# A change to a kernel

A Trainium2 kernel in Tile for eight cores. Each change is traced through the code before it is run; then its result is given, and at the end why.

## The inputs

From the reference program:

~~~python
D_MODEL = 1024
BATCH = 1
SEQ = 256
DEPTH = 2
GRID_W = 64
CTX_LEN = 256
N_MIXERS = 2
RET_HEADS = 4
RET_QK_DIM = D_MODEL // RET_HEADS
RET_V_DIM = 2 * D_MODEL // RET_HEADS
RET_CHUNK = 128
NAT_HEAD_DIM = 32
NAT_HEADS = D_MODEL // NAT_HEAD_DIM
NAT_WIN_ROWS = 8
NAT_WIN_COLS = 16
MLP_HIDDEN = 4 * D_MODEL
ROPE_BASE = 10000.0
LN_EPS = 1e-5
DN_ALPHA = (2.0 * DEPTH) ** 0.25
DN_BETA = (8.0 * DEPTH) ** -0.25
N_RET_LAYERS = (DEPTH + 1) // 2
N_NAT_LAYERS = DEPTH // 2
kernel_name = 'hybrid_retention_natten_dit'
_drawn_inputs = setup_float32
def setup_float32(seed: int = 0) -> dict:
    key = jax.random.key(0)
    ks = jax.random.split(key, 17)
    f32 = jnp.float32
    def nrm(k, shape, scale):
        return jax.random.normal(k, shape, f32) * scale
    qk_w = RET_HEADS * RET_QK_DIM
    v_w = RET_HEADS * RET_V_DIM
    base_decay = jnp.log(-jnp.log(1.0 - 2.0 ** (-5.0 - jnp.arange(RET_HEADS, dtype=f32))))
    return {
        'x': nrm(ks[0], (BATCH, SEQ, D_MODEL), 1.0),
        'c': nrm(ks[1], (BATCH, D_MODEL), 1.0),
        'ctx': nrm(ks[2], (BATCH, CTX_LEN, D_MODEL), 1.0),
        'c_ctx': nrm(ks[3], (D_MODEL,), 1.0),
        'ada_w': nrm(ks[4], (DEPTH, D_MODEL, 6 * D_MODEL), 0.5 * D_MODEL ** -0.5),
        'ada_b': nrm(ks[5], (DEPTH, 6 * D_MODEL), 0.02),
        'ret_w_in': nrm(ks[6], (N_RET_LAYERS, D_MODEL, 2 * qk_w + 2 * v_w), D_MODEL ** -0.5),
        'ret_w_o': nrm(ks[7], (N_RET_LAYERS, v_w, D_MODEL), DN_BETA * v_w ** -0.5),
        'ret_decay': base_decay + nrm(ks[8], (N_RET_LAYERS, 2, RET_HEADS), 0.1),
        'nat_w_in': nrm(ks[9], (N_NAT_LAYERS, D_MODEL, 3 * D_MODEL), D_MODEL ** -0.5),
        'nat_w_o': nrm(ks[10], (N_NAT_LAYERS, D_MODEL, D_MODEL), DN_BETA * D_MODEL ** -0.5),
        'nat_rpb': nrm(ks[11], (N_NAT_LAYERS, NAT_HEADS, 2 * NAT_WIN_ROWS - 1, 2 * NAT_WIN_COLS - 1), 0.1),
        'mlp_w1': nrm(ks[12], (DEPTH, D_MODEL, MLP_HIDDEN), D_MODEL ** -0.5),
        'mlp_w2': nrm(ks[13], (DEPTH, MLP_HIDDEN, D_MODEL), DN_BETA * MLP_HIDDEN ** -0.5),
        'ln_g': 1.0 + nrm(ks[14], (DEPTH, 2, D_MODEL), 0.02),
        'ln_b': nrm(ks[15], (DEPTH, 2, D_MODEL), 0.02),
    }
def setup_float32(seed=0):
    import zlib
    import numpy as np
    out = dict(_drawn_inputs(seed))
    spreads = {}
    factors = {'ada_b': 3.274, 'nat_rpb': 64.0}
    for name, (base, spread) in spreads.items():
        noise = np.random.default_rng([zlib.crc32(name.encode()), seed]).standard_normal(out[name].shape)
        drawn = base * np.exp(spread * noise) if base else spread * noise
        out[name] = jnp.asarray(drawn.astype(out[name].dtype))
    for name, factor in factors.items():
        out[name] = (out[name] * factor).astype(out[name].dtype)
    return out
def setup_inputs():
    return {k: jnp.asarray(v).astype(jnp.bfloat16) for k, v in setup_float32(0).items()}
~~~

## The kernel

This version passes the check below. Parts that the changes do not touch are left out, as marked.

~~~python
import numpy as np
import ml_dtypes
from concourse import mybir, bass
from concourse.libnrt import PhysicalAddress
BF = mybir.dt.bfloat16
F32 = mybir.dt.float32
ALU = mybir.AluOpType
ACT = mybir.ActivationFunctionType
AX = mybir.AxisListType
GROUPS = [list(range(8))]
ALPHA = (2.0 * 2) ** 0.25
EPS = 1e-5
# ... lines 13 to 23 left out
def _bf_consts():
    ident = np.eye(128, dtype=np.float32)
    se = np.zeros((128, 240), np.float32)
    sc = np.zeros((128, 176), np.float32)
# ... lines 28 to 30 left out
    flip = np.zeros((128, 128), np.float32)
    p_ = np.arange(128)
# ... lines 33 to 35 left out
    cs = np.clip(qc - 8, 0, 48)
    kc = np.arange(64)
    ok = (kc[None, :] >= cs[:, None]) & (kc[None, :] < cs[:, None] + 16)
    neg = np.where(ok, 0.0, -1e30)
    a_hi = float(np.float32(ALPHA).astype(ml_dtypes.bfloat16))
    out = [ident, se, sc, flip, neg, a_hi * ident, (ALPHA - a_hi) * ident]
    return np.concatenate(out, 1).astype(ml_dtypes.bfloat16)
def _f32_consts():
    p = np.arange(128)
# ... lines 45 to 51 stand in the diff
    r = (t // 64).astype(np.float32)[:, None] * inv
    c = (t % 64).astype(np.float32)[:, None] * inv
    half = (t >= 128).astype(np.float32)[:, None]
    return np.concatenate([np.cos(r), np.cos(c), np.sin(r), np.sin(c), half], 1).astype(np.float32)
def kernel(tc, ins, outs):
    import contextlib
    nc = tc.nc
    pid = nc.sync.partition_id()
# ... lines 60 to 66 left out
    pad_dram = nc.dram_tensor("rpb_pad", (64, 128), BF)
    with contextlib.ExitStack() as es:
        cst = es.enter_context(tc.sbuf_pool(name="cst", bufs=1))
        wts = es.enter_context(tc.sbuf_pool(name="wts", bufs=1))
        act = es.enter_context(tc.sbuf_pool(name="act", bufs=1))
        tmp = es.enter_context(tc.sbuf_pool(name="tmp", bufs=2))
# ... lines 73 to 75 left out
        def bank(shape, dt=F32, nm="bank"):
            return psp.tile(shape, dt, name=nm, tag="bank")
# ... lines 78 to 80 left out
        V, S_, P_, T_ = nc.vector, nc.scalar, nc.gpsimd, nc.tensor
        wz = cst.tile([128, 512], BF, name="wz")
        V.memset(wz[:], 0.0)
        wbank = wps.tile([128, 512], F32, name="wbank")
        def warm(n, cols=512):
            for _ in range(n):
                T_.matmul(wbank[:, 0:cols], lhsT=wz[:, 0:128], rhs=wz[:, 0:cols], start=True, stop=True)
        epsc = cst.tile([128, 1], F32, name="epsc")
        V.memset(epsc[:], EPS)
        pad = cst.tile([64, 128], BF, name="pad")
        V.memset(pad[:], 0.0)
        cvec = cst.tile([128, 2, 8], BF, name="cvec")
        S_.dma_start(out=cvec[:, 0], in_=ins["c"][0].rearrange("(p k) -> p k", p=128))
        S_.dma_start(out=cvec[:, 1], in_=ins["c_ctx"][:].rearrange("(p k) -> p k", p=128))
# ... lines 95 to 98 left out
        ab0a = cst.tile([128, 2], BF, name="ab0a")
        S_.dma_start(out=ab0a[:], in_=ins["ada_b"][0][bass.ds(pid_a * 256, 256)].rearrange("(b p) -> p b", p=128))
        cid = cst.tile([128, 128], BF, name="cid")
        S_.dma_start(out=cid[:], in_=bfc[:, 0:128])
        ident = cid[:]
        cb = cst.tile([128, 992], BF, name="cb")
# ... lines 105 to 110 left out
        wqk = wts.tile([128, 8, 2, 256], BF, name="wqk", tag="wqk")
        def load_wk(i):
            return nc.sync.dma_start(out=wqk[:, 4 * i:4 * i + 4, 1], in_=win[:, 4 * i:4 * i + 4, bass.ds(hh * 256 + 1024, 256)])
        load_wk(0)
        th = cst.tile([128, 2, 8], F32, name="th")
        S_.activation(th[:], cvec[:], ACT.Exp, scale=-1.0)
        V.tensor_scalar(out=th[:], in0=th[:], scalar1=1.0, scalar2=None, op0=ALU.add)
# ... lines 118 to 124 stand in the diff
        def ada_mm(w, nb):
            ps = bank([128, nb, 2], nm="ps_ada")
            for b in range(nb):
                for k in range(8):
                    T_.matmul(ps[:, b], lhsT=w[:, k, 128 * b:128 * b + 128], rhs=scv[:, k], start=(k == 0), stop=(k == 7))
            return ps
        def ada_send(ps, ab, nb, nm, st):
            mine = cst.tile([128, 2, nb], F32, name=f"mm{nm}")
            ev = V.tensor_tensor(out=mine[:], in0=ps[:].rearrange("p b v -> p v b"), in1=ab.unsqueeze(1).broadcast_to([128, 2, nb]), op=ALU.add)
            full = cst.tile([128, 2, 8, nb], F32, name=f"mf{nm}")
            with tc.collective(replica_groups=GROUPS, shared_outs=[full[:]], sems=1, stream=st) as cc:
                (r,) = cc.sems
                i = cc.remote_dma_broadcast_einops(full[:], mine[:], remote_sem=r, repeat="R p v b -> S p v R b")
                cc.wait_inc(r, i, acquire=[full[:]])
            return full[:].rearrange("p v r b -> p v (r b)"), ev
        warm(11)
        ps = ada_mm(aw0a, 2)
# ... lines 142 to 148 left out
        ij = cst.tile([64, 12, 2, 4, 16], BF, name="ij")
        for j in range(2):
            P_.tensor_copy(ij[:, :, j], ident[0:64, 0:48].rearrange("p (g c) -> p g c", c=4).unsqueeze(3).broadcast_to([64, 12, 4, 16]))
# ... lines 152 to 155 left out
        rope = cst.tile([128, 257], F32, name="rope")
        nc.sync.dma_start(out=rope[:], in_=ropec[bass.ds(jj * 128, 128), :])
        nc.sync.dma_start(out=fc[:, 0:132], in_=f32c[:, 0:132])
# ... lines 159 to 164 left out
        ab0b = cst.tile([128, 4], BF, name="ab0b")
        xT = act.tile([128, 2, 8, 128], BF, name="xT", tag="t4a")
        hT0 = act.tile([128, 2, 8, 128], BF, name="hT0", tag="t4b")
        for s in range(2):
            pt = bank([128, 8, 128], BF, nm="ps_xT")
            for k in range(8):
                T_.transpose(pt[:, k], xown[:, s, 128 * k:128 * k + 128], ident)
            if s == 0:
                V.tensor_copy(xT[:, s], pt[:])
            else:
                S_.copy(xT[:, s], pt[:])
            warm(2)
        nc.sync.dma_start(out=aw0b[:], in_=adw[0][:, :, bass.ds(pid * 512 + 2048, 512)])
        S_.dma_start(out=ab0b[:], in_=ins["ada_b"][0][bass.ds(pid_a * 512 + 2048, 512)].rearrange("(b p) -> p b", p=128))
        warm(4)
        op1 = cst.tile([128, 2, 8], F32, name="op1")
        V.tensor_scalar(out=op1[:], in0=mod0[:, :, 8:16], scalar1=1.0, scalar2=None, op0=ALU.add)
        for s in range(2):
            for k in range(8):
                if k not in (1, 4, 7):
                    V.tensor_scalar(out=hT0[:, s, k], in0=xT[:, s, k], scalar1=op1[:, s, k:k + 1], scalar2=mod0[:, s, k:k + 1], op0=ALU.mult, op1=ALU.add)
                else:
                    S_.activation(hT0[:, s, k], xT[:, s, k], ACT.Identity, scale=op1[:, s, k:k + 1], bias=mod0[:, s, k:k + 1])
        lam = cst.tile([128, 2], F32, name="lam")
        S_.activation(lam[:], dec[:], ACT.Exp)
        P_.tensor_scalar(out=lam[:], in0=lam[:], scalar1=-1.0, scalar2=None, op0=ALU.mult)
        lf, lb = lam[:, 0:1], lam[:, 1:2]
        sm = cst.tile([128, 12], F32, name="sm")
        P_.tensor_tensor(out=sm[:, 0:1], in0=lf, in1=J, op=ALU.mult)
        P_.tensor_scalar(out=sm[:, 1:2], in0=J, scalar1=-1.0, scalar2=1.0, op0=ALU.mult, op1=ALU.add)
        P_.tensor_tensor(out=sm[:, 1:2], in0=sm[:, 1:2], in1=lb, op=ALU.mult)
        P_.tensor_tensor(out=sm[:, 2:3], in0=sm[:, 0:1], in1=sm[:, 1:2], op=ALU.subtract)
        P_.tensor_tensor(out=sm[:, 3:4], in0=sm[:, 0:1], in1=sm[:, 1:2], op=ALU.add)
        P_.tensor_scalar(out=sm[:, 3:4], in0=sm[:, 3:4], scalar1=128.0, scalar2=None, op0=ALU.mult)
        P_.tensor_scalar(out=sm[:, 4:6], in0=lam[:], scalar1=256.0, scalar2=None, op0=ALU.mult)
        P_.tensor_scalar(out=sm[:, 6:7], in0=J, scalar1=256.0, scalar2=128.0, op0=ALU.mult, op1=ALU.add)
        P_.tensor_scalar(out=sm[:, 7:8], in0=J, scalar1=-256.0, scalar2=384.0, op0=ALU.mult, op1=ALU.add)
        P_.tensor_tensor(out=sm[:, 6:8], in0=sm[:, 6:8], in1=lam[:], op=ALU.mult)
        P_.tensor_scalar(out=sm[:, 8:9], in0=lb, scalar1=-1.0, scalar2=None, op0=ALU.mult)
# ... lines 204 to 208 left out
        P_.tensor_scalar(out=dpos, in0=diff, scalar1=0.0, scalar2=None, op0=ALU.max)
        P_.tensor_scalar(out=dneg, in0=diff, scalar1=0.0, scalar2=None, op0=ALU.min)
        def masks_act():
            S_.activation(e[0], dpos, ACT.Exp, scale=lf)
            S_.activation(e[1], dneg, ACT.Exp, scale=nlb)
            S_.activation(e[2], diff, ACT.Exp, scale=lf, bias=sm[:, 4:5])
            S_.activation(e[3], diff, ACT.Exp, scale=nlb, bias=sm[:, 5:6])
            S_.activation(e[4], diff, ACT.Exp, scale=lf, bias=sm[:, 6:7])
            S_.activation(e[5], diff, ACT.Exp, scale=nlb, bias=sm[:, 7:8])
            S_.activation(msk[:, 1, 0], diff, ACT.Exp, scale=sm[:, 2:3], bias=sm[:, 3:4])
        def masks_pool():
            P_.affine_select(out=e[0], in_=e[0], pattern=[[1, 128]], compare_op=ALU.is_ge, fill=0.0, base=0, channel_multiplier=-1)
            P_.affine_select(out=e[1], in_=e[1], pattern=[[-1, 128]], compare_op=ALU.is_ge, fill=0.0, base=0, channel_multiplier=1)
            P_.tensor_tensor(out=msk[:, 0, 0], in0=e[0], in1=e[1], op=ALU.add)
            P_.tensor_tensor(out=msk[:, 0, 1], in0=e[2], in1=e[3], op=ALU.add)
            P_.tensor_tensor(out=msk[:, 1, 1], in0=e[4], in1=e[5], op=ALU.add)
# ... lines 225 to 229 left out
        def proj(s, w, n=512, mid=None):
            ps = bank([128, n], nm="ps_proj")
            for k in range(8):
                if mid is not None and k in mid:
                    mid[k]()
                T_.matmul(ps[:], lhsT=hT0[:, s, k], rhs=w[:, k], start=(k == 0), stop=(k == 7))
# ... lines 236 to 238 left out
        def rope_lat(ps, i):
# ... lines 240 to 243 left out
            first = V.tensor_tensor(out=ra, in0=pv, in1=cosT, op=ALU.mult)
            V.tensor_tensor(out=rb, in0=pv, in1=sinT, op=ALU.mult)
            V.tensor_tensor(out=ov[:, :, 0], in0=ra[:, :, 0], in1=rb[:, :, 1], op=ALU.subtract)
            V.tensor_tensor(out=ov[:, :, 1], in0=ra[:, :, 1], in1=rb[:, :, 0], op=ALU.add)
            return first
        def qk_tr(i, s):
            pt = bank([128, 2, 128], BF, nm="ps_qkT")
            for d in range(2):
                T_.transpose(pt[:, d], qkb[:, s, i, 128 * d:128 * d + 128], ident)
            V.tensor_copy((kT if i else qT)[:, :, s], pt[:])
        psk = proj(0, wqk[:, :, 1], 256)
        ps = proj(1, wqk[:, :, 1], 256)
        S_.activation(qkb[:, 1, 1], ps[:], ACT.Copy)
        psq = proj(0, wqk[:, :, 0], 256)
        ps = proj(1, wqk[:, :, 0], 256)
        S_.copy(qkb[:, 1, 0], ps[:])
        rope_lat(psk, 1)
        rope_lat(psq, 0)
        ps = proj(0, wv[:])
        S_.copy(vv[:, 0], ps[:])
# ... lines 264 to 266 left out
        ps = proj(1, wv[:])
# ... lines 268 to 278 left out
        def silu_gate(ps):
            tg = tmp.tile([128, 512], F32, name="tg")
            S_.activation(tg[:], ps[:], ACT.Exp, scale=-1.0)
            S_.activation(tg[:], tg[:], ACT.Ln, bias=1.0)
            S_.activation(tg[:], tg[:], ACT.Exp, scale=-1.0)
            return tg, ps
        def silu_mul(s, t):
            V.tensor_tensor(out=sg[:, s], in0=t[0][:], in1=t[1][:], op=ALU.mult)
        g0 = silu_gate(proj(0, wg[:]))
        pada = ada_mm(aw0b, 4)
        mod0b, ev0b = ada_send(pada, ab0b[:], 4, "0b", 0)
        after(nc.sync.dma_start(out=cb[:, 128:992], in_=bfc[:, 128:992]), evkv)
        nc.sync.dma_start(out=fc[:, 132:388], in_=f32c[:, 132:388])
        xr = act.tile([128, 2, 256], BF, name="xr")
        for s in range(2):
            for j in range(2):
                v = ins[("x", "ctx")[s]][0][bass.ds(pid * 16 + 128 * j, 16), :]
# ... lines 296 to 301 stand in the diff
            for t_, nm in ((lng, "ln_g"), (lnb, "ln_b")):
                v = ins[nm].rearrange("a b (c f) -> c (a b) f", c=4)
                P_.dma_start(out=t_[0:64, n], in_=v[:, n].unsqueeze(1).broadcast_to([4, 16, 256]))
        for t_ in (lng, lnb):
            P_.dma_start(out=t_[64:128], in_=t_[0:64])
        w1, w2 = [], []
        def load_w1(l, dep=None):
            w = wts.tile([128, 8, 512], BF, name=f"w1_{l}", tag=("w10", "wqk")[l])
            d = nc.sync.dma_start(out=w[:], in_=ins["mlp_w1"][l].rearrange("(k p) n -> p k n", p=128))
            if dep is not None:
                after(d, dep)
            w1.append(w)
        def load_w2(l, dep=None):
            w = wts.tile([128, 4, 1024], BF, name=f"w2_{l}", tag=("w20", "wv")[l])
            d = nc.sync.dma_start(out=w[:], in_=ins["mlp_w2"][l].rearrange("(e p) n -> p e n", p=128))
            if dep is not None:
                after(d, dep)
            w2.append(w)
# ... lines 320 to 322 left out
        ab1 = cst.tile([128, 6], BF, name="ab1")
# ... lines 324 to 327 left out
        def mod_rows(l, parts, gates):
            mb = cst.tile([128, 64], BF, name=f"modbf{l}")
# ... lines 330 to 334 left out
        def mod_rows2(l, mb):
            pt = bank([64, 128], BF, nm="ps_modT")
            T_.transpose(pt[:], mb[:], ident)
            rows = cst.tile([64, 128], BF, name=f"modrows{l}")
            V.tensor_copy(rows[:], pt[:])
            return rows
        def row_pair(rows, x):
            ps = bank([128, 2, 2, 128], nm="ps_rows")
            for n in range(2):
                for u in range(2):
                    T_.matmul(ps[:, n, u], lhsT=ij[:, 2 * (x + n) + u].rearrange("p j c t -> p (j c t)"), rhs=rows[:], start=True, stop=True)
            return ps[:].rearrange("p n u f -> p n (u f)")
        def gate_mm(rows, r):
            pss = []
            for n in range(2):
                ps = bank([128, 4, 128], nm="ps_gate")
                for i in range(4):
                    T_.matmul(ps[:, i], lhsT=ident[0:64, r + 4 * n + i:r + 4 * n + i + 1].broadcast_to([64, 128]), rhs=rows[:], start=True, stop=True)
                pss.append(ps)
            return pss
        def gate_cp(pss, nm, tag=None):
            t_ = cst.tile([128, 1024], BF, name=nm, tag=tag or nm)
            for n in range(2):
                S_.copy(t_[:, 512 * n:512 * n + 512], pss[n][:].rearrange("p i f -> p (i f)"))
            return t_
        def gate_row(rows, r, nm, tag=None):
            return gate_cp(gate_mm(rows, r), nm, tag)
        def sel_e(c, j):
            o = 128 + 112 - (64 * j + 16 * c)
            return cb[:, o:o + 128]
        def sel_c(c):
            o = 368 + 48 - 16 * c
            return cb[:, o:o + 128]
        class Block:
# ... lines 369 to 371 left out
                self.dsts, self.n = dsts, 0
            def send(self, src, out=None, **kw):
                dst, sem = self.dsts[self.n], self.cc.sems[self.n]
                self.n += 1
                i = self.cc.remote_dma_broadcast_einops(dst[:] if out is None else out(dst), src, remote_sem=sem, **kw)
                self.cc.wait_inc(sem, i, acquire=[dst[:]])
                if self.n == len(self.dsts):
                    self.ctx.__exit__(None, None, None)
                return dst
            def a2a(self, src):
# ... lines 382 to 389 stand in the diff
            S_.activation(out, var, ACT.Ln, bias=epsc[:])
            S_.activation(out, out, ACT.Exp, scale=-0.5)
        S = act.tile([128, 2, 3, 128], BF, name="S")
        def scores(o, kt):
            ps = bank([128, 3, 128], nm="ps_s")
            for d in range(2):
                T_.matmul(ps[:, 0], lhsT=kt[:, d, 0], rhs=qT[:, d, 0], start=(d == 0), stop=(d == 1))
            for d in range(2):
                T_.matmul(ps[:, 1:3].rearrange("p a b -> p (a b)"), lhsT=kt[:, d, 1], rhs=qT[:, d].rearrange("p a b -> p (a b)"), start=(d == 0), stop=(d == 1))
            V.scalar_tensor_tensor(out=S[:, o, 0:2], in0=ps[:, 0:2], scalar=1.0 / 16.0, in1=msk[:, o], op0=ALU.mult, op1=ALU.mult)
            V.scalar_tensor_tensor(out=S[:, o, 2], in0=ps[:, 2], scalar=1.0 / 16.0, in1=msk[:, o, 0], op0=ALU.mult, op1=ALU.mult)
        scores(0, kT)
        scores(1, kTp)
        m0v = mod0b.rearrange("p v (n i) -> p v n i", n=4)
        xb = Block(1, rc_tile("c0", "rcB0"), *hT_tile("c0", "hTc0"), rc_tile("c1", "rcB1"), *hT_tile("c1", "hTc1"))
        mb0 = mod_rows(0, [(0, mod0b[:, 0, 8:24]), (16, mod0b[:, 1, 8:24])], (32, m0v[:, :, 0::3]))
        class LN:
            def __init__(self, nm, ax, ti, bf=False):
# ... lines 408 to 441 stand in the diff
                    f = slice(128 * u, 128 * u + 128)
                    V.scalar_tensor_tensor(out=self.hb[:, f], in0=self.t_[:, f], scalar=self.tot[:, 3:4], in1=B[:, f], op0=ALU.mult, op1=ALU.add)
# ... lines 444 to 450 stand in the diff
            def tr(self):
                self.pt = [bank([128, 128], BF, nm="ps_hT") for u in range(2)]
                for u in range(2):
                    T_.transpose(self.pt[u][:], self.hb[:, 128 * u:128 * u + 128], ident)
            def send(self, block):
                hT = []
                for u in range(2):
                    hs = act.tile([128, 128], BF, name=f"hs{self.nm}{u}")
                    self.ev = V.tensor_copy(hs[:], self.pt[u][:])
                    hT.append(block.gather(hs[:]))
                return hT
        onT, rst, on, omv = [], [], [], []
        def o_stats(s):
            st = act.tile([128, 6], F32, name=f"ost{s}")
            V.bn_stats(out=st[:], in_=po[s][:])
            mv = act.tile([128, 2], F32, name=f"omv{s}")
            V.bn_aggr(out=mv[:], in_=st[:])
            omv.append(mv)
            r_ = act.tile([128, 1], F32, name=f"orstd{s}")
            rstd_chain(r_[:], mv[:, 1:2])
            rst.append(r_)
        def on_mul(s):
            o_ = act.tile([128, 512], BF, name=f"on{s}", tag=f"PT{2 + s}")
            V.scalar_tensor_tensor(out=o_[:], in0=po[s][:], scalar=omv[s][:, 0:1], in1=sg[:, s], op0=ALU.subtract, op1=ALU.mult)
            on.append(o_)
        def on_tr(s):
            pt = bank([128, 4, 128], BF, nm="ps_onT")
            for e4 in range(4):
                T_.transpose(pt[:, e4], on[s][:, 128 * e4:128 * e4 + 128], ident)
            o_ = act.tile([128, 4, 128], BF, name=f"onT{s}", tag=f"PT{s}")
            S_.copy(o_[:], pt[:])
            onT.append(o_)
        def ab(nm, pair, li):
            a_ = cst.tile([128, 256], F32, name=f"A{nm}")
            b_ = cst.tile([128, 256], F32, name=f"B{nm}")
            V.scalar_tensor_tensor(out=a_[:], in0=pair[:, 1], scalar=1.0, in1=lng[:, li], op0=ALU.add, op1=ALU.mult)
            V.scalar_tensor_tensor(out=b_[:], in0=pair[:, 1], scalar=1.0, in1=lnb[:, li], op0=ALU.add, op1=ALU.mult)
            V.tensor_tensor(out=b_[:], in0=b_[:], in1=pair[:, 0], op=ALU.add)
            return a_, b_
        po = []
        def o_mm(s):
            ps = bank([128, 512], nm="ps_o")
# ... lines 493 to 496 left out
            for n, (o, b, v_) in enumerate(seq):
                T_.matmul(ps[:], lhsT=S[:, o, b], rhs=v_, start=(n == 0), stop=(n == len(seq) - 1))
            po.append(ps)
        silu_mul(0, g0)
        gt1, rws = [], []
        def head0():
            o_mm(0)
            o_stats(0)
        psg = proj(1, wg[:], 512, {4: head0, 6: lambda: rws.append(mod_rows2(0, mb0))})
        rows0 = rws[0]
# ... lines 507 to 517 stand in the diff
                if mid is not None and e4 == 2:
                    mid()
# ... lines 520 to 526 stand in the diff
        silu_mul(1, g1)
# ... lines 528 to 539 stand in the diff
        gmm = gate_mm(rows0, 48)
        lc[0].s2()
        lc[0].s3()
        gt1.append(gate_cp(gmm, "g1_1"))
        lc[0].n1(AB0[0][0][:])
        lc[0].n2(AB0[0][1][:])
        psy0 = y_mm(1, 0)
        lc[0].tr()
        hT1[0] = lc[0].send(xb)
# ... lines 549 to 551 left out
        rcs.append(xb.a2a(ys[1][:]))
        load_w2(0, evy1)
        load_aw1(3, 8)
        ax1[0] = lc[0].resid(0)
        AB0.append(ab("01", row_pair(rows0, 2), 0))
        gt2 = [gate_row(rows0, 40, "g2_0")]
        lc[1].begin()
# ... lines 559 to 562 left out
        def mlp1(l, hT, uT, m, mid=None):
            ps = bank([128, 2, 8, 16], nm="ps_u")
            for kk in range(8):
                if mid is not None and kk == 4:
                    mid()
                T_.matmul(ps[:], lhsT=w1[l][:, fblk(kk), 128 * m:128 * m + 128], rhs=rhs_k(hT, kk), start=(kk == 0), stop=(kk == 7))
            return square_relu(ps, uT, m)
        def square_relu(ps, uT, m):
            p_ = ps[:].rearrange("p j r t -> p (j r t)")
            ru = tmp.tile([128, 256], F32, name="ru")
            S_.activation(ru[:], p_, ACT.Relu)
            return V.tensor_tensor(out=uT[:, m].rearrange("p j r t -> p (j r t)"), in0=ru[:], in1=ru[:], op=ALU.mult)
        def mlp1_halves(l, hT, uT, mids):
            ps = [bank([128, 2, 8, 16], nm="ps_u") for m in range(4)]
            for u in range(2):
                for m in range(4):
                    if (u, m) in mids:
                        mids[u, m]()
                    for kk in range(4 * u, 4 * u + 4):
                        T_.matmul(ps[m][:], lhsT=w1[l][:, fblk(kk), 128 * m:128 * m + 128], rhs=rhs_k(hT, kk), start=(kk == 0), stop=(kk == 7))
                    if u == 1:
                        square_relu(ps[m], uT, m)
        def mlp2_mm(l, uT, j, mid=None):
            ps = [bank([128, 512], nm="ps_y2") for n in range(2)]
            for n, ms in ((0, (0, 1, 2)), (1, (0, 1, 2)), (0, (3,)), (1, (3,))) if j == 0 else ((0, (0, 1, 2, 3)), (1, (0, 1, 2, 3))):
                if mid is not None and ms == (3,) and n == 0:
                    mid()
                for m in ms:
                    T_.matmul(ps[n][:], lhsT=uT[:, m, j].rearrange("p r t -> p (r t)"), rhs=w2[l][:, m, 512 * n:512 * n + 512], start=(m == 0), stop=(m == 3))
# ... lines 592 to 609 stand in the diff
            lc[1].s3()
            lc[1].n1(AB0[1][0][:])
            lc[1].n2(AB0[1][1][:])
        mlp1_halves(0, hT1[0], uT[0], {(1, 0): lambda: gt2.append(gate_row(rows0, 56, "g2_1")), (1, 2): lc1a})
        lc1()
        nwin = ins["nat_w_in"][0].rearrange("(k p) n -> p k n", p=128)
        nw = wts.tile([128, 3, 8, 128], BF, name="nw", tag="wg")
        nwo = wts.tile([128, 1024], BF, name="nwo", tag="wo")
        def load_nw(i, dep=None):
            d = nc.sync.dma_start(out=nw[:, i], in_=nwin[:, :, bass.ds(pid * 128 + 1024 * i, 128)])
            if dep is not None:
                after(d, dep)
        rcm = [[None] * 2, [None] * 2]
        ps0 = mlp2_mm(0, uT[0], 0)
        mlp2_ev(ps0, ysm[0], 0, gt2[0])
        pada = ada_mm(aw1, 6)
        lc[1].tr()
        hT1[1] = lc[1].send(xb)
        mf1 = cst.tile([128, 2, 8, 6], F32, name="mf1")
        xb = Block(0, rc_tile("m00", "rcA0"), mf1, rc_tile("m01", "rcA1"))
        rcm[0][0] = xb.a2a(ysm[0][:, 0])
        mm1 = cst.tile([128, 2, 6], F32, name="mm1")
        V.tensor_tensor(out=mm1[:], in0=pada[:].rearrange("p b v -> p v b"), in1=ab1[:].unsqueeze(1).broadcast_to([128, 2, 6]), op=ALU.add)
        xb.send(mm1[:], repeat="R p v b -> S p v R b")
        ax1[1] = lc[1].resid(0)
        mod1 = mf1[:].rearrange("p v r b -> p v (r b)")
        ev01 = mlp2(0, uT[0], ysm[0], 1, gt2[0])
        rcm[0][1] = xb.a2a(ysm[0][:, 1])
        biasr = act.tile([128, 2, 4, 4, 64], BF, name="biasr", tag="t4e")
        for r in range(4):
            src = bass.AP(pad_dram, r * 16 * 128, [[1, 64], [128, 16], [1, 64]])
            d = nc.sync.dma_start(out=biasr[64 * (r % 2): 64 * (r % 2) + 64, r // 2].rearrange("p h i k -> p (h i) k"), in_=src)
            if r == 0:
                after(d, ev01)
        def bias_mask(j):
            b = biasr[:, j].rearrange("p h i k -> p (h i) k")
            P_.tensor_tensor(out=b, in0=b, in1=neg, op=ALU.add)
        le = [LN("e0", ax1[0], 0), LN("e1", ax1[1], 1)]
        hT2 = [None] * 2
# ... lines 649 to 654 stand in the diff
        nc.sync.dma_start(out=nwo[:], in_=ins["nat_w_o"][0])
        mlp1(0, hT1[1], uT[1], 1)
        m2 = []
        mlp1(0, hT1[1], uT[1], 2, lambda: m2.append(mod_rows2(1, mb1)))
        rows1 = m2[0]
# ... lines 660 to 666 stand in the diff
            le[0].s3()
            le[0].n1(AB1[0][0][:])
            le[0].n2(AB1[0][1][:])
        mlp1(0, hT1[1], uT[1], 3)
        bias_mask(0)
        le0()
        xb = Block(1, *hT_tile("e0", "hTe0"), rc_tile("m10", "rcB0"), rc_tile("m11", "rcB1"))
        pse = mlp2_mm(0, uT[1], 0)
        le[0].tr()
        hT2[0] = le[0].send(xb)
        mlp2_ev(pse, ysm[1], 0, gt2[1])
        rcm[1][0] = xb.a2a(ysm[1][:, 0])
        mlp2(0, uT[1], ysm[1], 1, gt2[1])
        rcm[1][1] = xb.a2a(ysm[1][:, 1])
        xe = Block(2, *hT_tile("e1", "hTe1"))
        g1n = gate_row(rows1, 48, "g1n", "g1_0")
        AB1.append(ab("11", row_pair(rows1, 2), 1))
        bias_mask(1)
        ax2 = le[0].resid(1)
        kN = act.tile([128, 2, 256], BF, name="kN")
        vN = act.tile([128, 4, 4, 33], BF, name="vN")
        P_.memset(vN[:, :, :, 32:33], 1.0)
        qz = act.tile([128, 4, 256], BF, name="qz", tag="qz")
        def nat_proj(i, s):
            ps = bank([128, 2, 8, 16], nm="ps_nat")
            for kk in range(8):
                T_.matmul(ps[:], lhsT=nw[:, i, fblk(kk)], rhs=rhs_k(hT2[s], kk), start=(kk == 0), stop=(kk == 7))
            return ps[:].rearrange("p j r t -> p (j r t)")
        def nat_v(s, ps=None):
            ps = nat_proj(2, s) if ps is None else ps
            vT = tmp.tile([128, 256], BF, name="vT")
            S_.copy(vT[:], ps)
            return vT
        def nat_vt(s, vT, eng):
            pt = bank([128, 2, 128], BF, nm="ps_vT")
            for j in range(2):
                T_.transpose(pt[:, j], vT[:, 128 * j:128 * j + 128], ident)
# ... lines 704 to 708 left out
        def score(j, hp, s, mid=None):
            ps = bank([128, 2, 256], nm="ps_sn")
            for i in range(2):
                h = 2 * hp + i
                if mid is not None and i == 1:
                    mid()
                T_.matmul(ps[:, i], lhsT=qz[:, h, 128 * j:128 * j + 128], rhs=kN[:, s], start=True, stop=(s == 1))
                if s == 0:
                    T_.matmul(ps[:, i], lhsT=flip, rhs=biasr[:, j, h].rearrange("p i k -> p (i k)"), start=False, stop=True)
            SC[j, hp, s] = ps
        def smax(j, hp, s):
            V.tensor_reduce(out=nmx[:, j, s, 2 * hp:2 * hp + 2], in_=SC[j, hp, s][:], axis=AX.X, op=ALU.max, negate=True)
        def sexp(j, hp, s):
            Pm = act.tile([128, 2, 256], BF, name=f"Pm{j}{hp}{s}")
            for i in range(2):
                h = 2 * hp + i
                S_.activation(Pm[:, i], SC[j, hp, s][:, i], ACT.Exp, bias=nmx[:, j, s, h:h + 1])
            Ps[j, hp, s] = Pm
        def ptr(j, hp, s, eng):
            pt = bank([128, 4, 128], BF, nm="ps_pT")
            for i in range(2):
                for k in range(2):
                    T_.transpose(pt[:, 2 * i + k], Ps[j, hp, s][:, i, 128 * k:128 * k + 128], ident)
            PT = act.tile([128, 4, 128], BF, name=f"PT{j}{hp}{s}", tag=f"PT{2 * j + hp}")
            if eng is not S_:
                eng.tensor_copy(PT[:], pt[:])
            else:
                S_.copy(PT[:], pt[:])
            PTs[j, hp, s] = PT
        def pv(j, hp, s):
            if s not in pso:
                pso[s] = bank([128, 2, 4, 33], nm="ps_on")
            for i in range(2):
                h = 2 * hp + i
                for k in range(2):
                    T_.matmul(pso[s][:, j, h], lhsT=PTs[j, hp, s][:, 2 * i + k], rhs=vN[:, 2 * s + k, h], start=(k == 0), stop=(k == 1))
        ysn = new_ys("n", "t4c")
        rcn = [None] * 2
        ol = act.tile([128, 2, 4, 33], F32, name="ol")
        def comb1a():
            mn = act.tile([128, 2, 4], F32, name="mn")
            V.tensor_tensor(out=mn[:], in0=nmx[:, :, 0], in1=nmx[:, :, 1], op=ALU.min)
            V.tensor_tensor(out=cmb[:], in0=mn[:].unsqueeze(2).broadcast_to([128, 2, 2, 4]), in1=nmx[:], op=ALU.subtract)
        def comb1b():
            S_.activation(cmb[:], cmb[:], ACT.Exp)
        oc = act.tile([128, 2, 4, 33], F32, name="oc")
        rs = act.tile([128, 2, 4], F32, name="rs")
        def weigh(s):
            out = (ol, oc)[s]
            for j in range(2):
                V.tensor_tensor(out=out[:, j], in0=pso[s][:, j], in1=cmb[:, j, s].unsqueeze(2).broadcast_to([128, 4, 33]), op=ALU.mult)
        def nat_o1():
            weigh(1)
            for j in range(2):
                V.tensor_tensor(out=oc[:, j], in0=ol[:, j], in1=oc[:, j], op=ALU.add)
# ... lines 764 to 766 left out
            for j in range(2):
                V.tensor_tensor(out=ob[j][:].rearrange("p (h d) -> p h d", h=4), in0=oc[:, j, :, 0:32], in1=rs[:, j].unsqueeze(2).broadcast_to([128, 4, 32]), op=ALU.mult)
            return ob
        def nat_o2(j, ob):
            pt = bank([128, 128], BF, nm="ps_obT")
            T_.transpose(pt[:], ob[:], ident)
            oT = act.tile([128, 128], BF, name=f"oT{j}")
            (S_.copy if j == 0 else V.tensor_copy)(oT[:], pt[:])
            return oT
        xn = []
        def nat_out(j, oT):
            for n in range(2):
# ... lines 779 to 794 stand in the diff
            S_.activation(qz[:, h], ps, ACT.Copy, scale=hm[:, h:h + 1])
# ... lines 796 to 801 stand in the diff
            le[1].tr()
            hT2.append(le[1].send(xe))
            xn.append(Block(0, rc_tile("n0", "rcA0"), rc_tile("n1", "rcA1"), *hT_tile("n", "hTc1")))
        score(0, 0, 0, e1_send)
        hT2[1] = hT2.pop()
        for h in range(2, 4):
            S_.activation(qz[:, h], ps, ACT.Copy, scale=hm[:, h:h + 1])
# ... lines 809 to 819 left out
        load_w1(1, le[1].ev)
        load_w2(1)
        P_.tensor_tensor(out=nwo[:], in0=nwo[:], in1=g1n[:], op=ALU.mult)
        psk, psv = [bank([128, 2, 8, 16], nm="ps_nat") for i in range(2)]
        def ctx_proj(i, ps, u):
            for kk in range(4 * u, 4 * u + 4):
                T_.matmul(ps[:], lhsT=nw[:, i, fblk(kk)], rhs=rhs_k(hT2[1], kk), start=(kk == 0), stop=(kk == 7))
# ... lines 827 to 864 left out
        pv(1, 1, 1)
        ob = nat_o1()
        warm(4)
        oT0 = nat_o2(0, ob[0])
        oT1 = nat_o2(1, ob[1])
        warm(1)
        nat_out(0, oT0)
# ... lines 872 to 882 stand in the diff
        ln.s3()
        ln.n1(AB2[0][:])
        ln.n2(AB2[1][:])
        warm(6)
# ... lines 887 to 892 stand in the diff
        u3 = new_u("2")
# ... lines 894 to 935 stand in the diff
        fin_add(1)
        fin_mean(0)
        fin_stats(1)
        x0 = fin_norm(0)
        fin_mean(1)
        fin_send(0, x0)
        fin_send(1, fin_norm(1))
        for j, engs in enumerate(((nc.sync,) * 4, (nc.scalar, nc.gpsimd, nc.sync, nc.scalar))):
            for c in range(4):
                engs[c].dma_start(out=ov[c, j], in_=og[64 * j + 16 * c:64 * j + 16 * c + 16])
~~~

## The check

Each version is built for the chip and then run in the instruction-level simulator with its race detector on. The run must end, and the outputs must be finite and agree with the reference within bounds. A version can fail by a data race, a semaphore race, a deadlock, NaN or inf, wrong values, a read of memory that it has not written, or a refusal by the build. The simulator fills memory that was never written with NaN and refuses most reads of bytes that still belong to an earlier tile. Tile gives a tile its slot at its first write; tiles of one tag take their slots in the order in which the code first writes them, while other ready work may be reordered; a deadlock over slots is found when the kernel is built.

## Change 1, to the kernel above

~~~diff
--- before.py
+++ after.py
@@ -45,7 +45,10 @@
     same = (p[:, None] // 64 == p[None, :] // 64) & (p[:, None] % 16 == p[None, :] % 16)
     diff = (p[None, :] - p[:, None]).astype(np.float32)
     hm = (p[:, None] // 32 == np.arange(4)[None, :]) * (32 ** -0.5)
-    return np.concatenate([diff, hm, same * (0.25 / 256.0), ALPHA * np.eye(128)], 1).astype(np.float32)
+    src = (p[:, None] // 16 % 2 == p[None, :] // 64) & (p[:, None] % 16 == p[None, :] % 16)
+    q = np.arange(192)
+    sre = (q[None, :] // 64 == 1) & (p[:, None] % 16 == q[None, :] % 16)
+    return np.concatenate([diff, hm, same / 1024.0, ALPHA * np.eye(128), src / 1024.0, sre / 1024.0], 1).astype(np.float32)
 def _rope_consts():
     inv = 1.0 / (10000.0 ** (np.arange(0, 128, 2, dtype=np.float32) / 128.0))
     t = np.arange(256)
@@ -118,7 +121,7 @@
         V.reciprocal(th[:], th[:])
         scv = cst.tile([128, 8, 2], BF, name="scv")
         V.tensor_tensor(out=scv[:].rearrange("p k v -> p v k"), in0=th[:], in1=cvec[:], op=ALU.mult)
-        fc = cst.tile([128, 388], F32, name="fc")
+        fc = cst.tile([128, 708], F32, name="fc")
         diff, hm, blk, aid = fc[:, 0:128], fc[:, 128:132], fc[:, 132:260], fc[:, 260:388]
         dec = cst.tile([128, 2], BF, name="dec")
         S_.dma_start(out=dec[:], in_=ins["ret_decay"][0].rearrange("a b -> b a").broadcast_to([128, 2]))
@@ -296,6 +299,7 @@
                 nc.sync.dma_start(out=xr[64 * j:64 * j + 64, s], in_=v.rearrange("t (c f) -> c t f", c=4))
         wo = wts.tile([128, 4, 1024], BF, name="wo", tag="wo")
         after(nc.sync.dma_start(out=wo[:], in_=ins["ret_w_o"][0].rearrange("(e p) n -> p e n", p=128)), ev0b)
+        nc.sync.dma_start(out=fc[:, 388:708], in_=f32c[:, 388:708])
         lng = cst.tile([128, 4, 256], BF, name="lng")
         lnb = cst.tile([128, 4, 256], BF, name="lnb")
         for n in range(4):
@@ -382,8 +386,14 @@
                 return self.send(src, rearrange="R (S t) f -> S (R t) f", sizes={"S": 8, "t": 16})
             def gather(self, src):
                 return self.send(src, out=lambda d: d[:].rearrange("p r j c t -> p r (j c t)"), repeat="R p f -> S p R f")
+        def row_sum(t, n):
+            return t[:, 1024 + 2 * n:1026 + 2 * n].bitcast(F32)
+        def row_sums(t):
+            return t[:, 1024:1028].bitcast(F32)
+        def sel_r(j):
+            return fc[:, 388:516] if j is None else fc[:, 516 + 64 - 64 * j:516 + 192 - 64 * j]
         def rc_tile(nm, tag):
-            return act.tile([128, 1024], BF, name=f"rc{nm}", tag=tag)
+            return act.tile([128, 1028], BF, name=f"rc{nm}", tag=tag)
         def hT_tile(nm, tag):
             return [act.tile([128, 8, 2, 4, 16], BF, name=f"hT{nm}{u}", tag=f"{tag}{u}") for u in "ab"]
         def rstd_chain(out, var):
@@ -408,34 +418,41 @@
                 self.nm, self.ax, self.ti = nm, ax, ti
                 self.ps = None
                 self.bf = bf
+            def pre(self):
+                nm = self.nm
+                self.axs = act.tile([128, 2], F32, name=f"axs{nm}")
+                P_.memset(self.axs[:, 1:2], 0.0)
+                j_ = tmp.tile([128, 256], BF, name="axj")
+                V.tensor_scalar(out=j_[:], in0=self.ax, scalar1=ALPHA, scalar2=0.0, op0=ALU.mult, op1=ALU.add, accum_out=self.axs[:, 0:1])
             def begin(self):
                 self.ps = bank([128, 256], nm="ps_red")
+                self.pm = bank([128, 3], nm="ps_st")
+                T_.matmul(self.pm[:, 0:2], lhsT=blk, rhs=self.axs[:], start=True, stop=False)
                 if self.bf:
                     T_.matmul(self.ps[:], lhsT=cb[:, 736:864], rhs=self.ax, start=True, stop=False)
                     T_.matmul(self.ps[:], lhsT=cb[:, 864:992], rhs=self.ax, start=False, stop=False)
                 else:
                     T_.matmul(self.ps[:], lhsT=aid, rhs=self.ax, start=True, stop=False)
-            def add(self, rc, sel, last):
+            def add(self, rc, sel, selr, last):
                 for c in range(4):
                     T_.matmul(self.ps[:], lhsT=sel(c), rhs=rc[:, 256 * c:256 * c + 256], start=False, stop=(last and c == 3))
+                T_.matmul(self.pm[:, 0:2], lhsT=selr, rhs=row_sums(rc), start=False, stop=last)
             def s1(self):
-                self.mv = [act.tile([128, 1], F32, name=f"mv{self.nm}{i}") for i in range(2)]
-                V.tensor_reduce(out=self.mv[0][:], in_=self.ps[:], axis=AX.X, op=ALU.add)
+                self.mv = act.tile([128, 1], F32, name=f"mv{self.nm}")
+                self.tot = act.tile([128, 4], F32, name=f"tot{self.nm}")
                 sq = tmp.tile([128, 256], BF, name="sqs")
-                S_.activation(sq[:], self.ps[:], ACT.Square, accum_out=self.mv[1][:])
+                S_.activation(sq[:], self.ps[:], ACT.Square, accum_out=self.mv[:])
+                V.tensor_scalar(out=self.tot[:, 0:1], in0=self.pm[:, 0:1], scalar1=self.pm[:, 1:2], scalar2=None, op0=ALU.add)
+                V.tensor_scalar(out=self.tot[:, 1:2], in0=self.tot[:, 0:1], scalar1=self.tot[:, 0:1], scalar2=-1.0, op0=ALU.mult, op1=ALU.mult)
             def s2(self):
-                self.pm = bank([128, 2], nm="ps_st")
-                for i in range(2):
-                    T_.matmul(self.pm[:, i:i + 1], lhsT=blk, rhs=self.mv[i][:], start=True, stop=True)
+                T_.matmul(self.pm[:, 2:3], lhsT=blk, rhs=self.mv[:], start=True, stop=True)
             def s3(self):
-                tot = act.tile([128, 4], F32, name=f"tot{self.nm}")
-                V.tensor_scalar(out=tot[:, 2:3], in0=self.pm[:, 0:1], scalar1=self.pm[:, 0:1], scalar2=self.pm[:, 1:2], op0=ALU.mult, op1=ALU.subtract)
-                V.tensor_scalar(out=tot[:, 2:3], in0=tot[:, 2:3], scalar1=-1.0, scalar2=0.0, op0=ALU.mult, op1=ALU.max)
+                tot = self.tot
+                V.tensor_scalar(out=tot[:, 2:3], in0=self.pm[:, 2:3], scalar1=tot[:, 1:2], scalar2=0.0, op0=ALU.add, op1=ALU.max)
                 rstd_chain(tot[:, 3:4], tot[:, 2:3])
-                self.tot = tot
             def n1(self, A):
                 self.t_ = tmp.tile([128, 256], F32, name="lnt")
-                V.scalar_tensor_tensor(out=self.t_[:], in0=self.ps[:], scalar=self.pm[:, 0:1], in1=A, op0=ALU.subtract, op1=ALU.mult)
+                V.scalar_tensor_tensor(out=self.t_[:], in0=self.ps[:], scalar=self.tot[:, 0:1], in1=A, op0=ALU.subtract, op1=ALU.mult)
             def n2(self, B):
                 self.hb = act.tile([128, 256], BF, name=f"hb{self.nm}", tag=f"hb{self.ti}")
                 for u in range(2):
@@ -444,7 +461,7 @@
             def resid(self, li):
                 nm = self.nm
                 z = act.tile([128, 256], F32, name=f"z{nm}", tag=f"z{self.ti}")
-                V.tensor_scalar(out=z[:], in0=self.ps[:], scalar1=self.pm[:, 0:1], scalar2=self.tot[:, 3:4], op0=ALU.subtract, op1=ALU.mult)
+                V.tensor_scalar(out=z[:], in0=self.ps[:], scalar1=self.tot[:, 0:1], scalar2=self.tot[:, 3:4], op0=ALU.subtract, op1=ALU.mult)
                 P_.tensor_tensor(out=z[:], in0=z[:], in1=lng[:, li], op=ALU.mult)
                 P_.tensor_tensor(out=z[:], in0=z[:], in1=lnb[:, li], op=ALU.add)
                 return z[:]
@@ -507,11 +524,14 @@
         on_mul(0)
         o_mm(1)
         on_tr(0)
+        lc = [LN(f"c{s}", xr[:, s], s, bf=True) for s in range(2)]
+        for s in range(2):
+            lc[s].pre()
         gt1.append(gate_row(rows0, 32, "g1_0"))
         g1 = silu_gate(psg)
         o_stats(1)
         rcs = []
-        ys = [act.tile([128, 1024], BF, name=f"ys{s}", tag=f"uT{s}") for s in range(2)]
+        ys = [act.tile([128, 1028], BF, name=f"ys{s}", tag=f"ysr{s}") for s in range(2)]
         def y_mm(s, n, mid=None):
             ps = bank([128, 512], nm="ps_y")
             for e4 in range(4):
@@ -520,7 +540,7 @@
                 T_.matmul(ps[:], lhsT=onT[s][:, e4], rhs=wo[:, e4, 512 * n:512 * n + 512], start=(e4 == 0), stop=(e4 == 3))
             return ps
         def y_ev(s, n, ps):
-            return V.scalar_tensor_tensor(out=ys[s][:, 512 * n:512 * n + 512], in0=ps[:], scalar=rst[s][:], in1=gt1[s][:, 512 * n:512 * n + 512], op0=ALU.mult, op1=ALU.mult)
+            return V.scalar_tensor_tensor(out=ys[s][:, 512 * n:512 * n + 512], in0=ps[:], scalar=rst[s][:], in1=gt1[s][:, 512 * n:512 * n + 512], op0=ALU.mult, op1=ALU.mult, accum_out=row_sum(ys[s], n))
         y_ev(0, 0, y_mm(0, 0))
         evy0 = y_ev(0, 1, y_mm(0, 1))
         rcs.append(xb.a2a(ys[0][:]))
@@ -528,12 +548,11 @@
         on_mul(1)
         load_w1(0, evy0)
         load_aw1(0, 3)
-        lc = [LN(f"c{s}", xr[:, s], s, bf=True) for s in range(2)]
         hT1, ax1 = [None] * 2, [None] * 2
         rp0 = row_pair(rows0, 0)
         lc[0].begin()
         warm(2)
-        lc[0].add(rcs[0], sel_c, True)
+        lc[0].add(rcs[0], sel_c, sel_r(None), True)
         lc[0].s1()
         AB0 = [ab("00", rp0, 0)]
         on_tr(1)
@@ -592,18 +611,18 @@
             return ps
         def mlp2_ev(ps, ys, j, gt):
             for n in range(2):
-                ev = V.tensor_tensor(out=ys[:, j, 512 * n:512 * n + 512], in0=ps[n][:], in1=gt[:, 512 * n:512 * n + 512], op=ALU.mult)
+                ev = V.scalar_tensor_tensor(out=ys[:, j, 512 * n:512 * n + 512], in0=ps[n][:], scalar=1.0, in1=gt[:, 512 * n:512 * n + 512], op0=ALU.mult, op1=ALU.mult, accum_out=row_sum(ys[:, j], n))
             return ev
         def mlp2(l, uT, ys, j, gt):
             return mlp2_ev(mlp2_mm(l, uT, j), ys, j, gt)
         def new_u(nm):
             return act.tile([128, 4, 2, 8, 16], BF, name=f"uT{nm}", tag=f"uT{int(nm) % 2}")
         def new_ys(nm, tag):
-            return act.tile([128, 2, 1024], BF, name=f"ysm{nm}", tag=tag)
+            return act.tile([128, 2, 1028], BF, name=f"ysm{nm}", tag=tag)
         uT = [new_u("0"), new_u("1")]
         ysm = [new_ys("m00", "t4b"), new_ys("m01", "t4a")]
         def lc1a():
-            lc[1].add(rcs[1], sel_c, True)
+            lc[1].add(rcs[1], sel_c, sel_r(None), True)
             lc[1].s1()
         def lc1():
             lc[1].s2()
@@ -649,6 +668,8 @@
         mb1 = mod_rows(1, [(0, mod1[:, 0, 0:16]), (16, mod1[:, 1, 0:16]), (32, mod1[:, 0, 24:40])],
                          (48, mod1[:, 0:1].rearrange("p v (n i) -> p v n i", n=6)[:, :, 2::3]))
         evu = mlp1(0, hT1[1], uT[1], 0)
+        for t in le:
+            t.pre()
         load_nw(1, evu)
         load_nw(0)
         load_nw(2)
@@ -660,7 +681,7 @@
         AB1 = [ab("10", row_pair(rows1, 0), 1)]
         le[0].begin()
         for j in range(2):
-            le[0].add(rcm[0][j], lambda c, j=j: sel_e(c, j), j == 1)
+            le[0].add(rcm[0][j], lambda c, j=j: sel_e(c, j), sel_r(j), j == 1)
         le[0].s1()
         def le0():
             le[0].s2()
@@ -779,16 +800,16 @@
                 ps = bank([128, 512], nm="ps_yn")
                 T_.matmul(ps[:], lhsT=oT[:], rhs=nwo[:, 512 * n:512 * n + 512], start=True, stop=True)
                 if n == 1:
-                    V.tensor_copy(ysn[:, j, 512:1024], ps[:])
+                    V.tensor_scalar(out=ysn[:, j, 512:1024], in0=ps[:], scalar1=1.0, scalar2=0.0, op0=ALU.mult, op1=ALU.add, accum_out=row_sum(ysn[:, j], 1))
                 else:
-                    S_.copy(ysn[:, j, 512 * n:512 * n + 512], ps[:])
+                    S_.activation(ysn[:, j, 0:512], ps[:], ACT.Copy, accum_out=row_sum(ysn[:, j], 0))
             rcn[j] = xn[0].a2a(ysn[:, j])
         pairs = [(0, 0), (0, 1), (1, 0), (1, 1)]
         le[1].begin()
         ps = nat_proj(1, 0)
         S_.copy(kN[:, 0], ps)
         for j in range(2):
-            le[1].add(rcm[1][j], lambda c, j=j: sel_e(c, j), j == 1)
+            le[1].add(rcm[1][j], lambda c, j=j: sel_e(c, j), sel_r(j), j == 1)
         le[1].s1()
         ps = nat_proj(0, 0)
         for h in range(2):
@@ -796,6 +817,8 @@
         le[1].s2()
         le[1].s3()
         le[1].n1(AB1[1][0][:])
+        ln = LN("n", ax2, 0)
+        ln.pre()
         le[1].n2(AB1[1][1][:])
         vT = nat_v(0)
         def e1_send():
@@ -872,11 +895,10 @@
         nat_out(1, oT1)
         AB2 = ab("2", row_pair(rows1, 4), 2)
         g2n = gate_row(rows1, 56, "g2n", "g1_1")
-        ln = LN("n", ax2, 0)
         ln.begin()
         warm(2)
         for j in range(2):
-            ln.add(rcn[j], lambda c, j=j: sel_e(c, j), j == 1)
+            ln.add(rcn[j], lambda c, j=j: sel_e(c, j), sel_r(j), j == 1)
         ln.s1()
         warm(4)
         ln.s2()
@@ -887,6 +909,8 @@
         ln.tr()
         hT3 = ln.send(xn[0])
         ax3 = ln.resid(2)
+        lf_ = LN("f", ax3, 0)
+        lf_.pre()
         warm(6)
         og = act.tile([128, 8, 256], BF, name="og", tag="t4e")
         xf = Block(1, rc_tile("f0", "rcB0"), rc_tile("f1", "rcB1"), og[0:64], og[64:128])
@@ -894,42 +918,46 @@
         ys3 = new_ys("m1", "t4d")
         mlp1_halves(1, hT3, u3, {})
         fps, fpm = [], []
-        fmv = [act.tile([128, 1], F32, name=f"fmv{i}") for i in range(2)]
-        ftot, fhb = act.tile([128, 2], F32, name="ftot"), act.tile([128, 256], BF, name="fhb")
+        fmv = act.tile([128, 1], F32, name="fmv")
+        ftot, fhb = act.tile([128, 4], F32, name="ftot"), act.tile([128, 256], BF, name="fhb")
+        def fin_begin(j):
+            fps.append(bank([128, 256], nm="ps_f"))
+            fpm.append(bank([128, 3], nm="ps_fst"))
+            T_.matmul(fpm[j][:, 0:2], lhsT=blk, rhs=lf_.axs[:], start=True, stop=False)
+            T_.matmul(fps[j][:], lhsT=aid, rhs=ax3, start=True, stop=False)
         def fin_add(j):
             for c in range(4):
                 T_.matmul(fps[j][:], lhsT=sel_e(c, j), rhs=rc3[j][:, 256 * c:256 * c + 256], start=False, stop=(c == 3))
+            T_.matmul(fpm[j][:, 0:2], lhsT=sel_r(j), rhs=row_sums(rc3[j]), start=False, stop=True)
         def fin_stats(j):
             h = slice(64 * j, 64 * j + 64)
-            V.tensor_reduce(out=fmv[0][h], in_=fps[j][h], axis=AX.X, op=ALU.add)
+            m, t_ = fpm[j], ftot
             sq = tmp.tile([128, 256], BF, name="sqs")
-            S_.activation(sq[h], fps[j][h], ACT.Square, accum_out=fmv[1][h])
+            S_.activation(sq[h], fps[j][h], ACT.Square, accum_out=fmv[h])
+            V.tensor_scalar(out=t_[h, 0:1], in0=m[h, 0:1], scalar1=m[h, 1:2], scalar2=None, op0=ALU.add)
+            V.tensor_scalar(out=t_[h, 1:2], in0=t_[h, 0:1], scalar1=t_[h, 0:1], scalar2=-1.0, op0=ALU.mult, op1=ALU.mult)
         def fin_mean(j):
             h = slice(64 * j, 64 * j + 64)
-            fpm.append(bank([128, 2], nm="ps_fst"))
-            for i in range(2):
-                T_.matmul(fpm[j][:, i:i + 1], lhsT=blk[h], rhs=fmv[i][h], start=True, stop=True)
+            T_.matmul(fpm[j][:, 2:3], lhsT=blk[h], rhs=fmv[h], start=True, stop=True)
         def fin_norm(j):
             h = slice(64 * j, 64 * j + 64)
             m, t_ = fpm[j], ftot
-            V.tensor_scalar(out=t_[h, 0:1], in0=m[h, 0:1], scalar1=m[h, 0:1], scalar2=m[h, 1:2], op0=ALU.mult, op1=ALU.subtract)
-            V.tensor_scalar(out=t_[h, 0:1], in0=t_[h, 0:1], scalar1=-1.0, scalar2=0.0, op0=ALU.mult, op1=ALU.max)
-            S_.activation(t_[h, 1:2], t_[h, 0:1], ACT.Ln, bias=epsc[h])
-            S_.activation(t_[h, 1:2], t_[h, 1:2], ACT.Exp, scale=-0.5)
+            V.tensor_scalar(out=t_[h, 2:3], in0=m[h, 2:3], scalar1=t_[h, 1:2], scalar2=0.0, op0=ALU.add, op1=ALU.max)
+            S_.activation(t_[h, 3:4], t_[h, 2:3], ACT.Ln, bias=epsc[h])
+            S_.activation(t_[h, 3:4], t_[h, 3:4], ACT.Exp, scale=-0.5)
             x = tmp.tile([128, 256], F32, name="lnt")
-            V.scalar_tensor_tensor(out=x[h], in0=fps[j][h], scalar=m[h, 0:1], in1=lng[h, 3], op0=ALU.subtract, op1=ALU.mult)
+            V.scalar_tensor_tensor(out=x[h], in0=fps[j][h], scalar=t_[h, 0:1], in1=lng[h, 3], op0=ALU.subtract, op1=ALU.mult)
             return x
         def fin_send(j, x):
             h, t_ = slice(64 * j, 64 * j + 64), ftot
-            V.scalar_tensor_tensor(out=fhb[h], in0=x[h], scalar=t_[h, 1:2], in1=lnb[h, 3], op0=ALU.mult, op1=ALU.add)
+            V.scalar_tensor_tensor(out=fhb[h], in0=x[h], scalar=t_[h, 3:4], in1=lnb[h, 3], op0=ALU.mult, op1=ALU.add)
             xf.send(fhb[h], repeat="R p f -> S p R f")
         rc3 = []
         for j in range(2):
             mlp2(1, u3, ys3, j, g2n)
             rc3.append(xf.a2a(ys3[:, j]))
         for j in range(2):
-            fps.append(bank([128, 256], nm="ps_f"))
-            T_.matmul(fps[j][:], lhsT=aid, rhs=ax3, start=True, stop=False)
+            fin_begin(j)
         ov = outs[0][0].rearrange("(j r t) (c f) -> c j t r f", j=2, r=8, c=4)
         fin_add(0)
         fin_stats(0)
~~~

### Trace

1. Hunks in order.
 - Constants: `_f32_consts` gains `src` (128 columns) and `sre` (192 columns).
 - `fc` grows from 388 to 708 columns, with a sync DMA for `388:708`.
 - Helpers `row_sum`, `row_sums` and `sel_r` are added; `rc_tile` becomes 1028 wide.
 - `LN` gains `pre` (tile `axs`, scratch `axj`). `pm` becomes `[128, 3]` and is first written in `begin`. `add` gains a matmul; `s1`/`s3` use `tot`; `resid` and `n1` read `tot`.
 - `lc` is built earlier. `ys` moves from tags `uT{s}` to `ysr{s}`, 1028 wide. `y_ev` and `mlp2_ev` gain `accum_out`; `new_ys` is 1028 wide.
 - `nat_out` gains accumulator outputs. `le`, `ln` and `lf_` call `pre`.
 - The final norm gets `fin_begin`, a four-column `ftot` and a single `fmv`.

2. Constant layout. 128 + 4 + 128 + 128 + 128 + 192 = 708, equal to the `fc` width. `sel_r(None)` is 388:516, which is `src`. `sel_r(0)` is 580:708 and `sel_r(1)` is 516:644, both inside `sre`. The DMAs fill 0:132, 132:388 and 388:708, so every column has a writer before `add`. How `f32c` is declared is left out.

3. Does `sel_r` give the mean? After the all-to-all, partition p of `rc` is (R, t), with t = p % 16. For j = 0, output column m maps to q = m + 64, and `q // 64 == 1` holds for m = 0..63. For j = 1, q = m, so m = 64..127 is kept. Each kept output sums the eight senders of its token over 1024. The two halves sit in columns 0 and 1, and `s1` adds them. `blk`, now `same / 1024.0`, equals the old `0.25 / 256.0` and adds the four column quarters of `ALPHA * ax`. These agree. For the retention blocks, `src` takes senders with R % 2 equal to the output half. The lines defining `jj` and filling `sc` are left out, so that parity cannot be compared with them; nothing printed contradicts it.

4. Variance. `tot[1]` = mean·mean·(−1). `s3` forms `pm[:, 2:3] + tot[1]`, clamped at 0: E[x²] − mean². `rstd_chain` fills `tot[3]`, which `n2` and `resid` read. In the final norm, `t_[h, 3:4]` is written in `fin_norm` and read in `fin_send`. All four columns have writers before their reads.

5. Bitcast views. In `ys` the sums start at byte 2048. In `ysm[:, 1]` they start at 2056 + 2048 = 4104, a multiple of 4. Row pitches 1028 and 2056 are even, so F32 views are whole. `row_sums` gives `[128, 2]`, matching `pm[:, 0:2]`. Both halves are written before each `a2a`: `y_ev` n = 0 and 1, `mlp2_ev` n = 0 and 1, and in `nat_out` ScalarE for half 0, VectorE for half 1. The `a2a` rearrange carries f = 1028 at both ends, and every source and destination of those sends is 1028 wide. The transfer moves bytes, so F32 halves viewed as BF are preserved.

6. Operand legality. `V.tensor_scalar(... in0=self.pm[:, 0:1], scalar1=self.pm[:, 1:2])` has two PSUM operands. The Trainium skill's PSUM page limits VectorE to one PSUM tensor input but says pointer scalars do not count. The accumulators are F32 in SBUF although the main outputs are BF. `P_.memset` touches SBUF only. In `pre`, `scalar2=0.0, op1=ALU.add` gives the sum whether op1 is the second operation or the reduction.

7. Is the open group in `pm` broken by the third column? `begin` starts columns 0:2, `add` continues and stops with `last`, then `s2` writes column 2 with `start=True`. The PSUM page says such a start clears the bits of the whole bank but not its data, and an accumulation would be lost only if a later matmul continued it. After `s2` nothing does. For `le`, j = 0 leaves it open, j = 1 closes it, and `s2` follows. `s1` reads columns 0 and 1 before `s2` in code, and Tile serializes two engines on one bank. In the end phase, `fpm[0]` and `fpm[1]` are separate banks; `fin_mean(0)` follows `fin_add(0)` and `fin_stats(0)`. Its half-K product writes column 2 only, and the read stays within `h`.

8. Banks: can holding `pm` from `begin` stop the build? `wbank` takes one 2 KiB bank, leaving at most seven; the `psp` line is left out. The tightest place is `mlp1_halves(0, ...)`: four `ps_u`, `lc[1].ps` and `lc[1].pm` are open (six) when the (1, 0) mid writes two `ps_gate`. In strict code order that is eight, against seven before.

9. The eight of step 8 is not forced. The first `ps_gate` takes slot seven; its `S_.copy` depends on that bank alone, so it can run and release it for the second. No cycle closes.

10. Other bank peaks. At `lc[0]`: ps, pm and two `gmm` make four. At `le[0]`, `pm` is last read in `s3`, where formerly `resid` held it, so ps + two `pse` + two `pt` make five. At the end, two `fps` and two `fpm` make four, with `mlp2` evacuated beforehand. These ease or stay small.

11. Slots in SBUF. `axs{nm}` is unique per LN. `z0` passes from `zc0` to `ze0` to `zn`; each reader (`pre`, `begin`) precedes the next writer in code. `ln.pre` reads `ax2`, made by `le[0].resid(1)` earlier; `lf_.pre` reads `ax3` right after it is made. `axj` has no readers, so its two slots rotate freely.

12. Space. New bytes per partition: two `ysr` about 4112, `fc` 1280, `axj` 1024, paddings and small tiles a few hundred; about 7 KiB in all. Many tiles are left out, so the total cannot be formed.

13. Removed waits. The `tensor_reduce` into `mv[0]` and its blk matmul are gone; the mean now depends on `rc` and `axs`, both tracked tiles. The old `ys`-to-`uT` slot wait disappears together with the sharing.

14. Weighing. No fault follows from printed lines. The riskiest access is the early `pm` bank across `mlp1_halves`; the independent `S_.copy(t_[:, 512 * n:512 * n + 512], ...)` per bank closes it. Residual risk lies in the unseen space total and head parity. The forecast is a pass.

Verdict before the run: it passes the check (chance of passing: 82 in 100).

### Result

The version produced NaN or inf.

~~~text
concourse.bass_interp.WorkerFailure: Worker process crashed during simulation: 2 (exit code 1), 5 (exit code 1), 8 (exit code 1)
Worker 2 raised bass_rust.NonfiniteError: ys0_684 has 1 nan elements, 0.006079766536964981%
(The other workers' errors are in this exception's `raised`, and on stderr.)
~~~

## Trying a fix

Worker 2 reports 1 NaN in `ys0_684`; the percentage gives 1/0.0000607977 = 16448 elements, which is 16 × 1028: one receiver's slice in `a2a`, read as BF. `row_sum` writes two F32 sums per row into `ys[0]`, and `Block.a2a` sends all 1028 columns as BF. The low 16 bits of a finite F32 are arbitrary mantissa bits; as a BF number they are NaN or inf when bits 7 to 14 are all ones, about one in 256. A slice has 32 such low halves. The widened send with the bitcast sums set this off. A repair can type the transfer so that every element is finite. An F32 view does so: the sums are themselves, and each pair of finite BF numbers takes its exponent from the finite upper one. Changing `a2a` at both ends also covers `ys[1]`, `ysm`, `ysn` and `ys3`.

~~~diff
--- before.py
+++ after.py
@@ -384,5 +384,5 @@
                 return dst
             def a2a(self, src):
-                return self.send(src, rearrange="R (S t) f -> S (R t) f", sizes={"S": 8, "t": 16})
+                return self.send(src.bitcast(F32), out=lambda d: d[:].bitcast(F32), rearrange="R (S t) f -> S (R t) f", sizes={"S": 8, "t": 16})
             def gather(self, src):
                 return self.send(src, out=lambda d: d[:].rearrange("p r j c t -> p r (j c t)"), repeat="R p f -> S p R f")
~~~

Both ends become 514 F32 columns over the same 2056 bytes, with no cast, so the bytes and the semaphore counts stay as they were. Every start is a multiple of four bytes, including `ysm[:, 1]` at 2056. Matmuls still read the data as BF and the sums as F32. The remaining risks are a whole-row bitcast refused by the build, and a fault later in the change, such as the meaning of an accumulator output, that the early stop hid. Chance of passing: 82 in 100.

The patched version passed the check.

The run confirms that an F32 view of the `a2a` transfer passes the check; it does not show which column held the NaN, and the patched version was not run on a chip. The patch only quiets the check: the same 2056 bytes per row reach the same readers. It gives up no overlap and no part of the change. All row-sum sends pass through `a2a`, so no other printed place needs mending.

## Why change 1 failed

The deciding rule, which the message's count in BF elements and the passing run both bear out: the simulator tests the elements of a transfer at the access pattern's dtype, not at the dtype in which the bytes were written or will be used. Before the change each row held 1024 BF values and nothing else, so the view and the data had one dtype, and finite data could not fail.

On a chip only the checker objects: source and destination dtypes are equal, so the DMA does not cast, and the readers take the same F32 bytes.

The trace in hindsight. Step 5 went wrong. It closed with "The transfer moves bytes, so F32 halves viewed as BF are preserved", which is true of the data. It assumed without checking that the simulator judges the bytes only where they are used as F32.

The check lists NaN or inf as a failure beside its demand that the outputs be finite. Counting would have shown the danger: two low halves per row over 128 rows make 256 nearly arbitrary 16-bit patterns per `ys`, on eight cores and several sends. A hit was close to certain.

Step 14 ranked the `pm` bank as the riskiest access, placed the residual risk in the space total and the head parity, and never carried the mixed-dtype send forward. The bank steps are not contradicted: the failing version was built and reached the send of `ys[0]`, and the patched version, which differs only in `a2a`, passed.

To carry over. When a change sends bytes that were written at one dtype through a view of another, as with F32 words packed into a BF tile, check at which dtype the transfer views those bytes: the simulator's NaN and inf test reads them at that dtype, and low mantissa halves will sometimes look like NaN or inf.
